# RMS-norm sum of squares pre-added on the Vector engine in groups of four chunks, with the SBUF layout repacked to make room

A Trainium2 kernel in raw Bass for eight cores, reviewed for correctness before it was run.

## The reference

~~~python
import jax, jax.numpy as jnp
from jax import lax
import numpy as np
D_MODEL = 1024
BATCH = 8
SEQ = 8192
DEPTH = 2
CHUNK = 64
GMLP_BLOCK = 128
A_HEADS = 4
A_HEAD_DIM = 128
D_A = A_HEADS * A_HEAD_DIM
B_GROUPS = 4
D_B = 512
CONV_WIDTH = 3
D_FF = 2816
N_BRANCH = 2
D_IN = 2 * D_A + 3 * D_B + N_BRANCH * D_MODEL
RMS_EPS = 1e-6
LN_EPS = 1e-5
kernel_name = "hybrid_gmlp_shortconv_gated_encoder"
def rms_norm(x, g):
    xf = x.astype(jnp.float32)
    y = xf * lax.rsqrt(jnp.mean(xf * xf, axis=-1, keepdims=True) + RMS_EPS)
    return (y * g.astype(jnp.float32)).astype(x.dtype)
def layer_norm(x, g, b):
    xf = x.astype(jnp.float32)
    mu = jnp.mean(xf, axis=-1, keepdims=True)
    var = jnp.mean(jnp.square(xf - mu), axis=-1, keepdims=True)
    y = (xf - mu) * lax.rsqrt(var + LN_EPS)
    return (y * g.astype(jnp.float32) + b.astype(jnp.float32)).astype(x.dtype)
def causal_dwconv(x, w):
    k, c = w.shape
    return lax.conv_general_dilated(
        x, w[:, None, :].astype(x.dtype), window_strides=(1,), padding=[(k - 1, 0)],
        dimension_numbers=("NWC", "WIO", "NWC"), feature_group_count=c)
def spatial_mask():
    idx = jnp.arange(GMLP_BLOCK) // CHUNK
    return idx[None, :] <= idx[:, None]
def gmlp_branch(u, v, ln_g, ln_b, w_s, b_s, mask):
    bsz, s, _ = u.shape
    u = jax.nn.gelu(u)
    v = layer_norm(jax.nn.gelu(v), ln_g, ln_b)
    vb = v.reshape(bsz, s // GMLP_BLOCK, GMLP_BLOCK, A_HEADS, A_HEAD_DIM)
    w_m = jnp.where(mask[None], w_s, jnp.zeros((), w_s.dtype))
    f = jnp.einsum("hij,bnjhd->bnihd", w_m, vb) + b_s.T[None, None, :, :, None]
    return u * f.reshape(bsz, s, D_A)
def setup_inputs(seed: int = 0) -> dict:
    key = jax.random.key(seed)
    ks = jax.random.split(key, 20)
    n = jax.random.normal
    f32 = jnp.float32
    return {
        "x": n(ks[0], (BATCH, SEQ, D_MODEL), f32),
        "norm1_g": 1.0 + 0.02 * n(ks[1], (DEPTH, D_MODEL), f32),
        "w_in": n(ks[2], (DEPTH, D_MODEL, D_IN), f32) * D_MODEL ** -0.5,
        "b_gate": 0.02 * n(ks[3], (DEPTH, N_BRANCH * D_MODEL), f32),
        "gmlp_ln_g": 1.0 + 0.02 * n(ks[4], (DEPTH, D_A), f32),
        "gmlp_ln_b": 0.02 * n(ks[5], (DEPTH, D_A), f32),
        "w_spatial": n(ks[6], (DEPTH, A_HEADS, GMLP_BLOCK, GMLP_BLOCK), f32) * (0.5 * GMLP_BLOCK ** -0.5),
        "b_spatial": 1.0 + 0.02 * n(ks[7], (DEPTH, A_HEADS, GMLP_BLOCK), f32),
        "w_shortconv": n(ks[8], (DEPTH, CONV_WIDTH, D_B), f32) * CONV_WIDTH ** -0.5,
        "w_branch": n(ks[9], (DEPTH, N_BRANCH, D_A, D_MODEL), f32) * D_A ** -0.5,
        "w_out": n(ks[10], (DEPTH, D_MODEL, D_MODEL), f32) * D_MODEL ** -0.5,
        "norm2_g": 1.0 + 0.02 * n(ks[11], (DEPTH, D_MODEL), f32),
        "w_ffn_up": n(ks[12], (DEPTH, D_MODEL, 2 * D_FF), f32) * D_MODEL ** -0.5,
        "w_ffn_conv": n(ks[13], (DEPTH, CONV_WIDTH, D_FF), f32) * CONV_WIDTH ** -0.5,
        "b_ffn_conv": 0.02 * n(ks[14], (DEPTH, D_FF), f32),
        "w_ffn_down": n(ks[15], (DEPTH, D_FF, D_MODEL), f32) * D_FF ** -0.5,
        "final_g": 1.0 + 0.02 * n(ks[16], (D_MODEL,), f32),
    }
def reference(x, norm1_g, w_in, b_gate, gmlp_ln_g, gmlp_ln_b, w_spatial, b_spatial,
              w_shortconv, w_branch, w_out, norm2_g, w_ffn_up, w_ffn_conv, b_ffn_conv,
              w_ffn_down, final_g):
    mask = spatial_mask()
    cuts = [D_A, 2 * D_A, 2 * D_A + D_B, 2 * D_A + 2 * D_B, 2 * D_A + 3 * D_B,
            2 * D_A + 3 * D_B + D_MODEL]
    for l in range(DEPTH):
        h = rms_norm(x, norm1_g[l])
        z = h @ w_in[l]
        u, v, bg, cg, hb, ga, gb = jnp.split(z, cuts, axis=-1)
        y_a = gmlp_branch(u, v, gmlp_ln_g[l], gmlp_ln_b[l], w_spatial[l], b_spatial[l], mask)
        y_b = bg * causal_dwconv(cg * hb, w_shortconv[l])
        g_a = jax.nn.sigmoid(ga + b_gate[l, :D_MODEL])
        g_b = jax.nn.sigmoid(gb + b_gate[l, D_MODEL:])
        merged = g_a * (y_a @ w_branch[l, 0]) + g_b * (y_b @ w_branch[l, 1])
        x = x + merged @ w_out[l]
        h = rms_norm(x, norm2_g[l])
        up = h @ w_ffn_up[l]
        gate, val = up[..., :D_FF], up[..., D_FF:]
        gate = causal_dwconv(gate, w_ffn_conv[l]) + b_ffn_conv[l]
        x = x + (jax.nn.silu(gate) * val) @ w_ffn_down[l]
    return rms_norm(x, final_g)
~~~

## The kernel before

This version passed the check below.

~~~python
import contextlib
import numpy as np
import concourse.bass as bass
import concourse.mybir as mybir
from concourse.bass_utils import run_bass_kernel_spmd
F32 = mybir.dt.float32
BF16 = mybir.dt.bfloat16
AF = mybir.ActivationFunctionType
ALU = mybir.AluOpType
D = 1024
DA = 512
DFF = 2816
DIN = 4608
DEPTH = 2
T = 512
NCH = 8
NFF = 22
NSCR = 5
NSQ = 3
NDN = 4
RMS_EPS = 1e-6
LN_EPS = 1e-5
LS = 136
O_N1G, O_BG, O_LNG, O_WSC, O_N2G, O_WFC, O_BFC = 0, 8, 24, 28, 40, 48, 114
O_FG = 2 * LS
NS = O_FG + 8
A_NAMES = ["G0", "G1", "G2", "G3", "G4", "G5", "G7", "PA0", "PB0", "G6", "G8", "PA1", "PB1", "WO0", "WO1"]
A_SIZE = [2048 if n[0] == "P" else 4096 for n in A_NAMES]
A_OFF = [sum(A_SIZE[:i]) for i in range(len(A_NAMES))]
A_TOT = sum(A_SIZE)
NUP = 11
UP_SZ = 4096
U_TOT = NUP * UP_SZ
DN_SZ = NFF * 128
D_TOT = NCH * DN_SZ
class Buf:
    __slots__ = ("name", "w", "rd", "rd_dma", "lo", "hi", "alias")
    def __init__(self, name, lo=0, hi=0):
        self.name = name
        self.w = None
        self.rd = {}
        self.rd_dma = []
        self.lo = lo
        self.hi = hi
        self.alias = None
class Op:
    __slots__ = ("eng", "fn", "deps", "sig", "need", "dma")
class Prog:
    ENGS = ("pe", "act", "dve", "pool", "sp")
    def __init__(self):
        self.q = {e: [] for e in self.ENGS}
        self.dma_cnt = {}
        self.last_dma = {}
        self.final = []
        self.placed = []
    def buf(self, name, lo=0, hi=0):
        b = Buf(name, lo, hi)
        if hi > lo:
            self.placed.append(b)
        return b
    def aliases(self, b):
        if b.alias is None:
            b.alias = [a for a in self.placed if a is not b and a.lo < b.hi and b.lo < a.hi]
        return b.alias
    def add(self, eng, fn, rd=(), wr=(), dma=None):
        op = Op()
        op.eng = eng
        op.fn = fn
        op.need = False
        op.dma = dma
        op.sig = None
        deps = []
        for b in rd:
            if b.w is not None:
                deps.append(b.w)
        for b in wr:
            if b.w is not None:
                deps.append(b.w)
            deps.extend(b.rd.values())
            deps.extend(b.rd_dma)
            for a in self.aliases(b):
                if a.w is not None:
                    deps.append(a.w)
                deps.extend(a.rd.values())
                deps.extend(a.rd_dma)
                a.w = None
                a.rd = {}
                a.rd_dma = []
        if dma is not None and dma in self.last_dma:
            deps.append(self.last_dma[dma])
        seen = set()
        dl = []
        for d in deps:
            if id(d) in seen:
                continue
            seen.add(id(d))
            if eng == "pe" and d.eng == "pe" and d.dma is None:
                continue
            dl.append(d)
            d.need = True
        op.deps = dl
        for b in wr:
            b.w = op
            b.rd = {}
            b.rd_dma = []
        for b in rd:
            if dma is not None:
                b.rd_dma.append(op)
            else:
                b.rd[eng] = op
        if dma is not None:
            self.dma_cnt[dma] = self.dma_cnt.get(dma, 0) + 16
            op.sig = (dma, self.dma_cnt[dma])
            op.need = True
            self.last_dma[dma] = op
        self.q[eng].append(op)
        return op
    def emit(self, block, sems):
        for e in ("pe", "act", "dve", "pool"):
            cnt = 0
            for op in self.q[e]:
                if op.dma is None and op.need:
                    cnt += 1
                    op.sig = (e, cnt)
        def run(e, eng):
            waited = {}
            for op in self.q[e]:
                need = {}
                for d in op.deps:
                    sname, val = d.sig
                    if val > need.get(sname, 0):
                        need[sname] = val
                for sname, val in need.items():
                    if waited.get(sname, 0) >= val:
                        continue
                    eng.wait_ge(sems[sname], val)
                    waited[sname] = val
                ins = op.fn(eng)
                if op.dma is not None:
                    ins.then_inc(sems[op.dma], 16)
                elif op.need:
                    ins.then_inc(sems[e], 1)
            for (fe, sname) in self.final:
                if fe == e:
                    eng.wait_ge(sems[sname], self.dma_cnt[sname])
        @block.tensor
        def _(t):
            run("pe", t)
        @block.scalar
        def _(s):
            run("act", s)
        @block.vector
        def _(v):
            run("dve", v)
        @block.gpsimd
        def _(g):
            run("pool", g)
        @block.sync
        def _(sp):
            run("sp", sp)
class Ring:
    def __init__(self, items):
        self.items = items
        self.i = 0
    def get(self):
        b, ap = self.items[self.i % len(self.items)]
        self.i += 1
        return b, ap
def build(S):
    NT = S // T
    nc = bass.Bass("TRN2", target_bir_lowering=False)
    P = Prog()
    x_d = nc.dram_tensor("x", [NT, 128, NCH * T], F32, kind="ExternalInput")
    o_d = nc.dram_tensor("out", [NT, 128, NCH * T], F32, kind="ExternalOutput")
    wa_d = nc.dram_tensor("w_mix", [DEPTH, 128, A_TOT], F32, kind="ExternalInput")
    wu_d = nc.dram_tensor("w_up", [DEPTH, 128, U_TOT], F32, kind="ExternalInput")
    wd_d = nc.dram_tensor("w_down", [DEPTH, 128, D_TOT], F32, kind="ExternalInput")
    sm_d = nc.dram_tensor("smalls", [128, NS], F32, kind="ExternalInput")
    wmt_d = nc.dram_tensor("wmt", [128, DEPTH * 4 * 128], F32, kind="ExternalInput")
    lnb_d = nc.dram_tensor("lnb", [1, DEPTH * DA], F32, kind="ExternalInput")
    bsr_d = nc.dram_tensor("bsr", [1, DEPTH * DA], F32, kind="ExternalInput")
    dn_d = nc.dram_tensor("dnscratch", [DEPTH, NCH, 128, DN_SZ], BF16)
    xm_d = [nc.dram_tensor("xmid%d" % i, [NT, 128, NCH * T], F32) for i in range(3)]
    with contextlib.ExitStack() as es:
        arena = es.enter_context(nc.sbuf_tensor("arena", [128, 53140], F32))
        base = nc.sbuf_base - 53140 * 4
        cur = {"o": 0}
        def at(name, shape, dt, off):
            return nc.alloc_sbuf_tensor_at(name, [128] + list(shape), dt, offset=base + off)
        def take(name, shape, dt, nb, n=1):
            off = cur["o"]
            cur["o"] += -(-nb // 32) * 32
            return at(name, shape, dt, off), off
        Z = 106496 + 40992
        wA = at("wA", [A_TOT], BF16, 0)
        wU = at("wU", [U_TOT], BF16, 0)
        wD = at("wD", [NDN, DN_SZ], BF16, U_TOT * 2)
        o = A_TOT * 2
        vns = at("vns", [4, T], BF16, o)
        V_OFF = o
        o += 4096
        yas = at("yas", [4, T], BF16, o)
        YA_OFF = o
        o += 4096
        ybs = at("ybs", [4, T], BF16, o)
        YB_OFF = o
        o += 4096
        gu = at("gu", [4, T], F32, o)
        GU_OFF = o
        o += 8192
        gv = at("gv", [4, T], F32, o)
        mgs = at("mgs", [NCH, T], BF16, o)
        GV_OFF = o
        o += 8192
        hs1 = at("hs1", [NCH, T], BF16, o)
        HS1_OFF = o
        o += 8192
        PB_ST = (T + 2) * 4
        pbs = at("pbs", [2, T + 2], F32, o)
        PB_OFF = o
        o += 2 * PB_ST
        assert o <= Z, (o, Z)
        o = (U_TOT + NDN * DN_SZ) * 2
        acts = at("acts", [NFF, T], BF16, o)
        AC_OFF = o
        o += NFF * T * 2
        gbs = at("gbs", [3, T + 2], F32, o)
        GB_OFF = o
        o += 3 * PB_ST
        assert o <= Z
        cur["o"] = Z
        xs, X_OFF = take("xs", [2, NCH, T], F32, 2 * NCH * T * 4)
        hs0, HS0_OFF = take("hs0", [NCH, T], BF16, NCH * T * 2)
        scr, SC_OFF = take("scr", [NSCR, T], F32, NSCR * T * 4)
        sqs, SQ_OFF = take("sqs", [NSQ, T], BF16, NSQ * T * 2)
        rstd_sb, RS_OFF = take("rstd_sb", [T], F32, T * 4)
        sm, _ = take("sm", [NS], F32, NS * 4)
        wmt_b, _ = take("wmt_b", [DEPTH * 4, 128], BF16, DEPTH * 4 * 256)
        cst, _ = take("cst", [DEPTH * 4, 128], F32, DEPTH * 4 * 512)
        ones_b, _ = take("ones_b", [128], BF16, 256)
        halo_b, _ = take("halo_b", [4, 2], F32, 32)
        halo_g, _ = take("halo_g", [NFF, 2], F32, NFF * 8)
        stats, _ = take("stats", [4, 6], F32, 96)
        mv, _ = take("mv", [4, 2], F32, 32)
        sd4, _ = take("sd4", [4], F32, 16)
        rs4, _ = take("rs4", [4], F32, 16)
        nm4, _ = take("nm4", [4], F32, 16)
        assert cur["o"] <= 53140 * 4, cur["o"]
        wm_f = at("wm_f", [DEPTH * 4, 128], F32, X_OFF + 16384)
        lnb_bc = at("lnb_bc", [DEPTH * DA], F32, X_OFF + 16384 + 4096)
        bsr = at("bsr", [DEPTH * DA], F32, X_OFF + 16384 + 8192)
        ones_f = at("ones_f", [128], F32, X_OFF + 16384 + 12288)
        psb = [es.enter_context(nc.psum_tensor("ps%d" % i, [128, T], F32)) for i in range(8)]
        NW = 8
        sem_names = ["pe", "act", "dve", "pool"] + ["d_m%d" % i for i in range(4)] + \
                    ["d_w%d" % i for i in range(NW)] + ["d_n%d" % i for i in range(NDN)] + \
                    ["d_x%d%d" % (b, h) for b in range(2) for h in range(NCH)] + \
                    ["d_s%d%d" % (b, q) for b in range(2) for q in range(4)]
        sems = {n: es.enter_context(nc.semaphore(n)) for n in sem_names}
        block = es.enter_context(nc.Block())
        cnt = {"w": 0}
        B_const = P.buf("const")
        B_cst = P.buf("cst")
        B_x = [[P.buf("x%d_%d" % (b, c), X_OFF + b * 16384 + c * 2048, X_OFF + b * 16384 + (c + 1) * 2048)
                for c in range(NCH)] for b in range(2)]
        B_stg = P.buf("stg", X_OFF + 16384, X_OFF + 16384 + 12800)
        B_hs = [[P.buf("h%d_%d" % (j, c), off + c * 1024, off + (c + 1) * 1024) for c in range(NCH)]
                for j, off in ((0, HS0_OFF), (1, HS1_OFF))]
        hs = [hs0, hs1]
        B_gu = [P.buf("gu%d" % c, GU_OFF + c * 2048, GU_OFF + (c + 1) * 2048) for c in range(4)]
        B_gv = [P.buf("gv%d" % c, GV_OFF + c * 2048, GV_OFF + (c + 1) * 2048) for c in range(4)]
        B_mg = [P.buf("mg%d" % c, GV_OFF + c * 1024, GV_OFF + (c + 1) * 1024) for c in range(NCH)]
        B_vn = [P.buf("vn%d" % c, V_OFF + c * 1024, V_OFF + (c + 1) * 1024) for c in range(4)]
        B_ya = [P.buf("ya%d" % c, YA_OFF + c * 1024, YA_OFF + (c + 1) * 1024) for c in range(4)]
        B_yb = [P.buf("yb%d" % c, YB_OFF + c * 1024, YB_OFF + (c + 1) * 1024) for c in range(4)]
        B_act = [P.buf("ac%d" % c, AC_OFF + c * 1024, AC_OFF + (c + 1) * 1024) for c in range(NFF)]
        B_wa = [P.buf("wa%d" % i, 2 * A_OFF[i], 2 * (A_OFF[i] + A_SIZE[i])) for i in range(len(A_NAMES))]
        B_wu = [P.buf("wu%d" % i, 2 * i * UP_SZ, 2 * (i + 1) * UP_SZ) for i in range(NUP)]
        B_wd = [P.buf("wd%d" % i, 2 * (U_TOT + i * DN_SZ), 2 * (U_TOT + (i + 1) * DN_SZ)) for i in range(NDN)]
        B_dnd = [[P.buf("dnd%d_%d" % (l, c)) for c in range(NCH)] for l in range(DEPTH)]
        B_xm = [[[P.buf("xm%d_%d_%d" % (i, n, q)) for q in range(4)] for n in range(NT)] for i in range(3)]
        B_halo_b = [P.buf("hb%d" % i) for i in range(4)]
        B_halo_g = [P.buf("hg%d" % i) for i in range(NFF)]
        B_st = P.buf("stats")
        B_rstd = P.buf("rstd")
        R_ps = Ring([(P.buf("ps%d" % i), psb[i]) for i in range(7)])
        B_ss = P.buf("ss")
        ps_ss = psb[7]
        R_scr = Ring([(P.buf("scr%d" % i), scr[:, i, :]) for i in range(NSCR)])
        R_sq = Ring([(P.buf("sq%d" % i), sqs[:, i, :]) for i in range(NSQ)])
        def two(nm, t, off, n):
            return Ring([((P.buf("%s%d" % (nm, i), off + i * PB_ST + 8, off + (i + 1) * PB_ST),
                           P.buf("%sh%d" % (nm, i), off + i * PB_ST, off + i * PB_ST + 8)), t[:, i, :])
                         for i in range(n)])
        R_pb = two("pb", pbs, PB_OFF, 2)
        R_gb = two("gb", gbs, GB_OFF, 3)
        def smc(col):
            return sm[:, col:col + 1]
        def mm(out_ap, lhsT, rhs, start, stop, rd, wr):
            P.add("pe", lambda e: e.matmul(out_ap, lhsT=lhsT, rhs=rhs, start=start, stop=stop), rd=rd, wr=wr)
        def act_fn(out_ap, in_ap, func, rd, wr, scale=None, bias=None):
            kw = {}
            if scale is not None:
                kw["scale"] = scale
            if bias is not None:
                kw["bias"] = bias
            P.add("act", lambda e: e.activation(out=out_ap, in_=in_ap, func=func, **kw), rd=rd, wr=wr)
        def stt(out_ap, in0, scalar, in1, op0, op1, rd, wr):
            P.add("dve", lambda e: e.scalar_tensor_tensor(out=out_ap, in0=in0, scalar=scalar, in1=in1,
                                                          op0=op0, op1=op1), rd=rd, wr=wr)
        def tt(out_ap, in0, in1, op, rd, wr, eng="dve"):
            P.add(eng, lambda e: e.tensor_tensor(out=out_ap, in0=in0, in1=in1, op=op), rd=rd, wr=wr)
        def cp(out_ap, in_ap, rd, wr):
            P.add("dve", lambda e: e.tensor_copy(out=out_ap, in_=in_ap), rd=rd, wr=wr)
        def dma(eng, out_ap, in_ap, sem, rd, wr):
            P.add(eng, lambda e: e.dma_start(out=out_ap, in_=in_ap), rd=rd, wr=wr, dma=sem)
        PH = [("A", 0), ("F", 0), ("A", 1), ("F", 1)]
        NG = 4 * NT
        def wdma(out_ap, in_ap, wr, rd=()):
            dma("pool", out_ap, in_ap, "d_w%d" % (cnt["w"] % NW), rd, wr)
            cnt["w"] += 1
        def load_wA(l, i, rd=()):
            wdma(wA[:, A_OFF[i]:A_OFF[i] + A_SIZE[i]], wa_d.ap()[l, :, A_OFF[i]:A_OFF[i] + A_SIZE[i]], [B_wa[i]], rd)
        def load_wU(l, i):
            wdma(wU[:, i * UP_SZ:(i + 1) * UP_SZ], wu_d.ap()[l, :, i * UP_SZ:(i + 1) * UP_SZ], [B_wu[i]])
        def cast_wD(l, c):
            wdma(dn_d.ap()[l, c, :, :], wd_d.ap()[l, :, c * DN_SZ:(c + 1) * DN_SZ], [B_dnd[l][c]])
        def src_tile(ph, n):
            if ph == 0:
                return x_d, None
            return xm_d[ph - 1], B_xm[ph - 1][n]
        def load_x(g, parts=2):
            ph, n = g // NT, g % NT
            b = g % 2
            d, bufs = src_tile(ph, n)
            w = NCH // parts
            for h in range(parts):
                c0 = h * w
                rd = [] if bufs is None else bufs[c0 // 2:(c0 + w + 1) // 2]
                dma("sp", xs[:, b, c0:c0 + w, :].rearrange("p c t -> p (c t)"),
                    d.ap()[n, :, c0 * T:(c0 + w) * T], "d_x%d%d" % (b, h), rd, B_x[b][c0:c0 + w])
        def store_x(g, q):
            ph, n = g // NT, g % NT
            b = g % 2
            if ph == 3:
                d, wr = o_d, []
            else:
                d, wr = xm_d[ph], [B_xm[ph][n][q]]
            dma("sp", d.ap()[n, :, 2 * q * T:2 * (q + 1) * T],
                xs[:, b, 2 * q:2 * q + 2, :].rearrange("p c t -> p (c t)"), "d_s%d%d" % (b, q),
                B_x[b][2 * q:2 * q + 2], wr)
        nst = {"n": 0, "pend": []}
        def norm_sq(g, c):
            b = g % 2
            qb, qap = R_sq.get()
            act_fn(qap, xs[:, b, c, :], AF.Square, rd=[B_x[b][c]], wr=[qb])
            nst["pend"].append((qb, qap))
        def norm_sum(k=1):
            for _ in range(k):
                qb, qap = nst["pend"].pop(0)
                i = nst["n"]
                mm(ps_ss[:], ones_b[:], qap, i == 0, i == NCH - 1, rd=[qb, B_const], wr=[B_ss])
                nst["n"] = (i + 1) % NCH
        def norm_rstd():
            assert nst["n"] == 0 and not nst["pend"]
            act_fn(rstd_sb[:], ps_ss[:], AF.Sqrt, rd=[B_ss], wr=[B_rstd], scale=1.0 / D, bias=RMS_EPS)
            P.add("dve", lambda e: e.reciprocal(out=rstd_sb[:], in_=rstd_sb[:]), rd=[B_rstd], wr=[B_rstd])
        def gcol(g):
            k, l = PH[g // NT]
            return l * LS + (O_N1G if k == "A" else O_N2G)
        def hsel(g):
            return (g % 2) if PH[g // NT][0] == "A" else 0
        def norm_apply(g, c):
            b, j = g % 2, hsel(g)
            stt(hs[j][:, c, :], xs[:, b, c, :], smc(gcol(g) + c), rstd_sb[:], ALU.mult, ALU.mult,
                rd=[B_x[b][c], B_rstd, B_const], wr=[B_hs[j][c]])
        def residual(g, c, pb_, pap):
            b = g % 2
            tt(xs[:, b, c, :], xs[:, b, c, :], pap[:], ALU.add, rd=[B_x[b][c], pb_], wr=[B_x[b][c]])
        def aw(name):
            i = A_NAMES.index(name)
            return B_wa[i], A_OFF[i]
        def stage_U(g):
            j = hsel(g)
            wb, wo = aw("G0")
            for c in range(4):
                pb_, pap = R_ps.get()
                for k in range(NCH):
                    mm(pap[:], wA[:, wo + k * 512 + c * 128: wo + k * 512 + (c + 1) * 128], hs[j][:, k, :],
                       k == 0, k == NCH - 1, rd=[wb, B_hs[j][k]], wr=[pb_])
                act_fn(gu[:, c, :], pap[:], AF.Gelu_apprx_tanh, rd=[pb_], wr=[B_gu[c]])
        def stage_OUT(g):
            wbs = [aw("WO0"), aw("WO1")]
            for c in range(NCH):
                wb, wo = wbs[c // 4]
                cc = c % 4
                pb_, pap = R_ps.get()
                for k in range(NCH):
                    mm(pap[:], wA[:, wo + k * 512 + cc * 128: wo + k * 512 + (cc + 1) * 128], mgs[:, k, :],
                       k == 0, k == NCH - 1, rd=[wb, B_mg[k]], wr=[pb_])
                residual(g, c, pb_, pap)
                if c % 2 == 1:
                    store_x(g, c // 2)
        def stage_V(g):
            j = hsel(g)
            wb, wo = aw("G1")
            for b in range(4):
                pb_, pap = R_ps.get()
                for k in range(NCH):
                    mm(pap[:], hs[j][:, k, b * 128:(b + 1) * 128], wA[:, wo + k * 512: wo + (k + 1) * 512],
                       k == 0, k == NCH - 1, rd=[wb, B_hs[j][k]], wr=[pb_])
                act_fn(gv[:, b, :], pap[:], AF.Gelu_apprx_tanh, rd=[pb_], wr=[B_gv[b]])
                P.add("dve", lambda e, b=b: e.bn_stats(out=stats[:, b, :], in_=gv[:, b, :]),
                      rd=[B_gv[b]], wr=[B_st])
                P.add("dve", lambda e, b=b: e.bn_aggr(out=mv[:, b, :], in_=stats[:, b, :]),
                      rd=[B_st], wr=[B_st])
        def ln_finalize():
            act_fn(sd4[:], mv[:, :, 1], AF.Sqrt, rd=[B_st], wr=[B_st], bias=LN_EPS)
            P.add("dve", lambda e: e.reciprocal(out=rs4[:], in_=sd4[:]), rd=[B_st], wr=[B_st])
            stt(nm4[:], mv[:, :, 0], -1.0, rs4[:], ALU.mult, ALU.mult, rd=[B_st], wr=[B_st])
            for b in range(4):
                act_fn(vns[:, b, :], gv[:, b, :], AF.Identity, rd=[B_gv[b], B_st], wr=[B_vn[b]],
                       scale=rs4[:, b:b + 1], bias=nm4[:, b:b + 1])
        def spatial(l):
            so = l * LS
            for hd in range(4):
                pb_, pap = R_ps.get()
                for b in range(4):
                    mm(pap[:, b * 128:(b + 1) * 128], vns[:, b, hd * 128:(hd + 1) * 128],
                       wmt_b[:, l * 4 + hd, :], True, True, rd=[B_vn[b], B_cst], wr=[pb_])
                p3 = pap[:].rearrange("p (b i) -> p b i", b=4)
                cb = cst[:, l * 4 + hd, :].unsqueeze(1).broadcast_to([128, 4, 128])
                stt(p3, p3, smc(so + O_LNG + hd), cb, ALU.mult, ALU.add, rd=[pb_, B_const, B_cst], wr=[pb_])
                tt(yas[:, hd, :], pap[:], gu[:, hd, :], ALU.mult, rd=[pb_, B_gu[hd]], wr=[B_ya[hd]])
        def conv_chunk(g, l, c, after):
            so = l * LS
            j = hsel(g)
            pbB, papB = R_ps.get()
            pbC, papC = R_ps.get()
            pbH, papH = R_ps.get()
            for gi, (nm, pb_, pap_) in enumerate((("G3", pbC, papC), ("G4", pbH, papH), ("G2", pbB, papB))):
                wb_, wo_ = aw(nm)
                for k in range(NCH):
                    mm(pap_[:], wA[:, wo_ + k * 512 + c * 128: wo_ + k * 512 + (c + 1) * 128], hs[j][:, k, :],
                       k == 0, k == NCH - 1, rd=[wb_, B_hs[j][k]], wr=[pb_])
                after(c * 3 + gi)
            csb, csap = R_scr.get()
            act_fn(csap, papC[:], AF.Copy, rd=[pbC], wr=[csb])
            (qb, qh), qap = R_pb.get()
            hb = B_halo_b[c]
            cp(qap[:, 0:2], halo_b[:, c, :], [hb], [qh])
            tt(qap[:, 2:T + 2], csap, papH[:], ALU.mult, rd=[csb, pbH], wr=[qb])
            act_fn(halo_b[:, c, :], qap[:, T:T + 2], AF.Copy, rd=[qb], wr=[hb])
            ab, aap = R_scr.get()
            act_fn(aap, qap[:, 2:T + 2], AF.Copy, rd=[qb, B_const], wr=[ab], scale=smc(so + O_WSC + 8 + c))
            stt(aap, qap[:, 1:T + 1], smc(so + O_WSC + 4 + c), aap, ALU.mult, ALU.add,
                rd=[qb, qh, ab, B_const], wr=[ab])
            stt(aap, qap[:, 0:T], smc(so + O_WSC + c), aap, ALU.mult, ALU.add,
                rd=[qb, qh, ab, B_const], wr=[ab])
            tt(ybs[:, c, :], aap, papB[:], ALU.mult, rd=[ab, pbB], wr=[B_yb[c]])
        def last_sums():
            norm_sum(2)
            norm_rstd()
        def gates_mm(g, l, c, between=None):
            so = l * LS
            j = hsel(g)
            grp, cc = c // 4, c % 4
            wga, oga = aw("G%d" % (5 + grp))
            wgb, ogb = aw("G%d" % (7 + grp))
            res = []
            for (w_, o_, bc) in ((wga, oga, 0), (wgb, ogb, 8)):
                pb_, pap = R_ps.get()
                for k in range(NCH):
                    mm(pap[:], wA[:, o_ + k * 512 + cc * 128: o_ + k * 512 + (cc + 1) * 128], hs[j][:, k, :],
                       k == 0, k == NCH - 1, rd=[w_, B_hs[j][k]], wr=[pb_])
                if between is not None and bc == 0:
                    between()
                sb_, sap = R_scr.get()
                act_fn(sap, pap[:], AF.Sigmoid, rd=[pb_, B_const], wr=[sb_], bias=smc(so + O_BG + bc + c))
                res.append((sb_, sap))
            return res
        def branch_mm(c, sg):
            grp, cc = c // 4, c % 4
            ps = []
            for (nm, ys, By) in (("PA%d" % grp, yas, B_ya), ("PB%d" % grp, ybs, B_yb)):
                w_, o_ = aw(nm)
                pb_, pap = R_ps.get()
                for k in range(4):
                    mm(pap[:], wA[:, o_ + k * 512 + cc * 128: o_ + k * 512 + (cc + 1) * 128], ys[:, k, :],
                       k == 0, k == 3, rd=[w_, By[k]], wr=[pb_])
                ps.append((pb_, pap))
            for (sb_, sap), (pb_, pap) in zip(sg, ps):
                tt(sap, sap, pap[:], ALU.mult, rd=[sb_, pb_], wr=[sb_])
            tt(mgs[:, c, :], sg[0][1], sg[1][1], ALU.add, rd=[sg[0][0], sg[1][0]], wr=[B_mg[c]])
        def tile_A(g):
            k, l = PH[g // NT]
            n = g % NT
            nxt = g + 1
            stage_U(g)
            if n > 0:
                stage_OUT(g - 1)
            if g == 0:
                stage_V(g)
                init_consts()
                load_x(nxt)
            else:
                load_x(nxt)
                stage_V(g)
            def after(gi):
                if 6 <= gi <= 11:
                    norm_sum()
                if 4 <= gi <= 11:
                    norm_sq(nxt, gi - 4)
            for c in range(4):
                conv_chunk(g, l, c, after)
                if c == 0:
                    ln_finalize()
                if c == 2:
                    spatial(l)
            sg = gates_mm(g, l, 0, last_sums)
            apply_at = {1: (0,), 2: (1, 2), 3: (3,), 4: (4, 5), 5: (6,), 6: (7,)}
            for c in range(NCH):
                nsg = gates_mm(g, l, c + 1) if c + 1 < NCH else None
                branch_mm(c, sg)
                for a in apply_at.get(c, ()):
                    norm_apply(nxt, a)
                sg = nsg
            if n == NT - 1:
                stage_OUT(g)
        def tile_F(g):
            k, l = PH[g // NT]
            so = l * LS
            n = g % NT
            nxt = g + 1 if g + 1 < NG else None
            last = g // NT == 3
            j = hsel(g)
            st8 = {}
            def s1(c):
                i, jj = c // 2, c % 2
                wb_, wo_ = B_wu[i], i * UP_SZ
                pg, apg = R_ps.get()
                pv, apv = R_ps.get()
                for (pb_, ap_, off) in ((pg, apg, 0), (pv, apv, 256)):
                    for kk in range(NCH):
                        mm(ap_[:], wU[:, wo_ + kk * 512 + off + jj * 128: wo_ + kk * 512 + off + (jj + 1) * 128],
                           hs[j][:, kk, :], kk == 0, kk == NCH - 1, rd=[wb_, B_hs[j][kk]], wr=[pb_])
                (gb_, gh_), gap = R_gb.get()
                hg = B_halo_g[c]
                cp(gap[:, 0:2], halo_g[:, c, :], [hg], [gh_])
                act_fn(gap[:, 2:T + 2], apg[:], AF.Copy, rd=[pg], wr=[gb_])
                act_fn(halo_g[:, c, :], apg[:, T - 2:T], AF.Copy, rd=[pg, gh_], wr=[hg])
                ab, aap = R_scr.get()
                act_fn(aap, apg[:], AF.Identity, rd=[pg, B_const], wr=[ab],
                       scale=smc(so + O_WFC + 2 * NFF + c), bias=smc(so + O_BFC + c))
                st8[c] = (gb_, gh_, gap, ab, aap, pv, apv)
            def s2(c):
                gb_, gh_, gap, ab, aap, pv, apv = st8[c]
                stt(aap, gap[:, 1:T + 1], smc(so + O_WFC + NFF + c), aap, ALU.mult, ALU.add,
                    rd=[gb_, gh_, ab, B_const], wr=[ab])
                stt(aap, gap[:, 0:T], smc(so + O_WFC + c), aap, ALU.mult, ALU.add,
                    rd=[gb_, gh_, ab, B_const], wr=[ab])
                act_fn(aap, aap, AF.Silu, rd=[ab], wr=[ab])
            def s3(c):
                gb_, gh_, gap, ab, aap, pv, apv = st8[c]
                tt(acts[:, c, :], aap, apv[:], ALU.mult, rd=[ab, pv], wr=[B_act[c]])
                del st8[c]
            for it in range(NFF + 2):
                if it < NFF:
                    s1(it)
                    if nxt is not None:
                        if it == 10:
                            load_x(nxt)
                        if 14 <= it <= 21:
                            norm_sq(nxt, it - 14)
                        if 16 <= it <= 21:
                            norm_sum()
                    if last and n > 0:
                        if it == 0:
                            norm_sum(2)
                        if it == 1:
                            norm_rstd()
                        if 2 <= it <= 9:
                            final_apply(g - 1, it - 2)
                            if it % 2 == 1:
                                store_x(g - 1, it // 2 - 1)
                if 0 <= it - 1 < NFF:
                    s2(it - 1)
                if 0 <= it - 2 < NFF:
                    s3(it - 2)
            HEAD = 3
            KS = 17
            pend = []
            def dn_group(c, k0, k1, pb_, pap, slot):
                for kk in range(k0, k1):
                    mm(pap[:], wD[:, slot, kk * 128:(kk + 1) * 128], acts[:, kk, :],
                       kk == 0, kk == NFF - 1, rd=[B_wd[slot], B_act[kk]], wr=[pb_])
            def dn_end(c, pb_, pap, slot):
                residual(g, c, pb_, pap)
                load_dn()
                if last:
                    norm_sq(g, c)
                    if c >= 2:
                        norm_sum()
                elif c % 2 == 1:
                    store_x(g, c // 2)
                if nxt is not None:
                    norm_apply(nxt, c)
            slots = [dn["acq"] + c for c in range(NCH)]
            dn["acq"] += NCH
            for c in range(HEAD):
                pb_, pap = R_ps.get()
                pend.append((c, pb_, pap, slots[c] % NDN))
                dn_group(c, 0, KS, pb_, pap, slots[c] % NDN)
                if c == 0 and nxt is not None:
                    norm_sum(2)
                    norm_rstd()
            for (c, pb_, pap, s_) in pend:
                dn_group(c, KS, NFF, pb_, pap, s_)
                dn_end(c, pb_, pap, s_)
            for c in range(HEAD, NCH):
                pb_, pap = R_ps.get()
                dn_group(c, 0, NFF, pb_, pap, slots[c] % NDN)
                dn_end(c, pb_, pap, slots[c] % NDN)
            if last and nxt is None:
                norm_sum(2)
                norm_rstd()
                for q in range(4):
                    final_apply(g, 2 * q)
                    final_apply(g, 2 * q + 1)
                    store_x(g, q)
        def final_apply(g, c):
            b = g % 2
            stt(xs[:, b, c, :], xs[:, b, c, :], smc(O_FG + c), rstd_sb[:], ALU.mult, ALU.mult,
                rd=[B_x[b][c], B_rstd, B_const], wr=[B_x[b][c]])
        dn = {"acq": 0, "ld": 0}
        NDQ = DEPTH * NT * NCH
        def load_dn():
            q = dn["ld"]
            if q >= NDQ:
                return
            dn["ld"] += 1
            l, c, s_ = q // (NT * NCH), q % NCH, q % NDN
            if q % (NT * NCH) < NDN and q > 0 and not dn.get("ok"):
                dn["ld"] -= 1
                return
            dma("sp", wD[:, s_, :], dn_d.ap()[l, c, :, :], "d_n%d" % s_, [B_dnd[l][c]], [B_wd[s_]])
        def first_dn(l):
            dn["ok"] = True
            assert dn["ld"] == l * NT * NCH
            for _ in range(NDN):
                load_dn()
            dn["ok"] = False
        def init_consts():
            P.add("dve", lambda e: e.memset(wm_f[64:128, :, 0:64], 0.0), rd=[B_stg], wr=[B_stg])
            P.add("dve", lambda e: e.tensor_copy(out=wmt_b[:], in_=wm_f[:]), rd=[B_stg], wr=[B_cst])
            for l in range(DEPTH):
                pb_, pap = R_ps.get()
                for hd in range(4):
                    a = l * 4 + hd
                    mm(pap[:, hd * 128:(hd + 1) * 128],
                       lnb_bc[:, l * DA + hd * 128: l * DA + (hd + 1) * 128], wm_f[:, a, :], True, False,
                       rd=[B_stg], wr=[pb_])
                    mm(pap[:, hd * 128:(hd + 1) * 128], ones_f[0:1, :],
                       bsr[0:1, l * DA + hd * 128: l * DA + (hd + 1) * 128], False, True,
                       rd=[B_stg], wr=[pb_])
                P.add("act", lambda e, l=l, pap=pap: e.activation(
                    out=cst[:, l * 4:(l + 1) * 4, :],
                    in_=pap[:].rearrange("p (a i) -> p a i", a=4), func=AF.Copy), rd=[pb_], wr=[B_cst])
        dma("sp", sm[:], sm_d.ap()[:, :], "d_m0", (), [B_const])
        load_x(0, parts=8)
        for i in range(len(A_NAMES)):
            load_wA(0, i, [B_x[0][4]] if i == 0 else ())
        P.add("dve", lambda e: e.memset(ones_b[:], 1.0), wr=[B_const])
        P.add("dve", lambda e: e.memset(ones_f[:], 1.0), wr=[B_stg])
        P.add("dve", lambda e: e.memset(halo_b[:], 0.0), wr=B_halo_b)
        P.add("dve", lambda e: e.memset(halo_g[:], 0.0), wr=B_halo_g)
        dma("sp", wm_f[:].rearrange("p a i -> p (a i)"), wmt_d.ap()[:, :], "d_m1", (), [B_stg])
        dma("sp", lnb_bc[:], lnb_d.ap()[0:1, :].broadcast_to([128, DEPTH * DA]), "d_m2", (), [B_stg])
        dma("sp", bsr[0:1, :], bsr_d.ap()[:, :], "d_m3", (), [B_stg])
        for c in range(NCH):
            norm_sq(0, c)
            norm_sum()
        norm_rstd()
        for c in range(NCH):
            norm_apply(0, c)
        for g in range(NG):
            ph, n = g // NT, g % NT
            kind, l = PH[ph]
            if n == 0 and ph >= 2:
                if kind == "A":
                    P.add("dve", lambda e: e.memset(halo_b[:], 0.0), wr=B_halo_b)
                else:
                    P.add("dve", lambda e: e.memset(halo_g[:], 0.0), wr=B_halo_g)
            if kind == "A":
                tile_A(g)
            else:
                tile_F(g)
            if n == 2 and ph == 0:
                for ll in range(DEPTH):
                    for c in range(NCH):
                        cast_wD(ll, c)
            if n == NT - 1 and ph < 3:
                if kind == "A":
                    for i in range(NUP):
                        load_wU(l, i)
                    first_dn(l)
                else:
                    for i in range(len(A_NAMES)):
                        load_wA(l + 1, i)
        for b in range(2):
            for q in range(4):
                P.final.append(("sp", "d_s%d%d" % (b, q)))
        P.emit(block, sems)
    return nc
def _cols(v):
    return np.ascontiguousarray(v.reshape(-1, 128).T)
def _taps(w):
    k, m = w.shape
    n = m // 128
    return np.ascontiguousarray(w.reshape(k, n, 128).transpose(2, 0, 1).reshape(128, k * n))
def _smalls(inp):
    parts = []
    for l in range(DEPTH):
        parts += [_cols(inp["norm1_g"][l]), _cols(inp["b_gate"][l]), _cols(inp["gmlp_ln_g"][l]),
                  _taps(inp["w_shortconv"][l]), _cols(inp["norm2_g"][l]), _taps(inp["w_ffn_conv"][l]),
                  _cols(inp["b_ffn_conv"][l])]
    parts.append(_cols(inp["final_g"]))
    sm = np.ascontiguousarray(np.concatenate(parts, axis=1).astype(np.float32))
    assert sm.shape == (128, NS), sm.shape
    return sm
def _rows(w):
    k, m = w.shape
    return w.reshape(k // 128, 128, m).transpose(1, 0, 2).reshape(128, -1)
def _mix(inp, l):
    win, wbr, wo = inp["w_in"][l], inp["w_branch"][l], inp["w_out"][l]
    parts = []
    for n in A_NAMES:
        if n[0] == "G":
            i = int(n[1:])
            parts.append(_rows(win[:, i * 512:(i + 1) * 512]))
        elif n[0] == "P":
            i = int(n[2:])
            parts.append(_rows(wbr[0 if n[1] == "A" else 1][:, i * 512:(i + 1) * 512]))
        else:
            i = int(n[2:])
            parts.append(_rows(wo[:, i * 512:(i + 1) * 512]))
    return np.concatenate(parts, axis=1)
def _up(w):
    parts = []
    for i in range(NUP):
        piece = np.concatenate([w[:, i * 256:(i + 1) * 256], w[:, DFF + i * 256:DFF + (i + 1) * 256]], axis=1)
        parts.append(_rows(piece))
    return np.concatenate(parts, axis=1)
def _down(w):
    return np.concatenate([_rows(w[:, c * 128:(c + 1) * 128]) for c in range(NCH)], axis=1)
_NC_CACHE = {}
def kernel(**inputs):
    inp = {k: np.asarray(v) for k, v in inputs.items()}
    x = inp["x"]
    Bsz, S, _ = x.shape
    assert Bsz == 8 and S % T == 0
    NT = S // T
    if S not in _NC_CACHE:
        _NC_CACHE[S] = build(S)
    nc = _NC_CACHE[S]
    shared = {
        "w_mix": np.ascontiguousarray(np.stack([_mix(inp, l) for l in range(DEPTH)])),
        "w_up": np.ascontiguousarray(np.stack([_up(inp["w_ffn_up"][l]) for l in range(DEPTH)])),
        "w_down": np.ascontiguousarray(np.stack([_down(inp["w_ffn_down"][l]) for l in range(DEPTH)])),
        "smalls": _smalls(inp),
        "wmt": np.ascontiguousarray(inp["w_spatial"].transpose(3, 0, 1, 2).reshape(128, DEPTH * 4 * 128)),
        "lnb": np.ascontiguousarray(inp["gmlp_ln_b"].reshape(1, DEPTH * DA)),
        "bsr": np.ascontiguousarray(inp["b_spatial"].reshape(1, DEPTH * DA)),
    }
    in_maps = []
    for b in range(8):
        m = dict(shared)
        m["x"] = np.ascontiguousarray(
            x[b].T.reshape(NCH, 128, NT, T).transpose(2, 1, 0, 3).reshape(NT, 128, NCH * T))
        in_maps.append(m)
    res = run_bass_kernel_spmd(nc, in_maps, core_ids=list(range(8)))
    out = np.stack([
        np.asarray(r["out"]).reshape(NT, 128, NCH, T).transpose(0, 3, 2, 1).reshape(S, D)
        for r in res.results], axis=0)
    return out.astype(np.float32, copy=False)
~~~

## The change

Each RMS norm used eight ones-matrix matmuls to sum squared activations across partitions. The change squares each chunk into an fp32 ring, adds four chunks together on the Vector engine, and rounds once to bf16, so that only two matmuls per tile are left on TensorE. The start-up norm and the tail of the last tile keep a direct path for lower latency. Space for the new fp32 buffers comes from a shorter `sqs` ring, from placing `vns` and `yas` at one offset, and from a slightly larger arena.

~~~diff
--- before.py
+++ after.py
@@ -15,9 +15,9 @@
 T = 512
 NCH = 8
 NFF = 22
 NSCR = 5
-NSQ = 3
+NSQ = 2
 NDN = 4
 RMS_EPS = 1e-6
 LN_EPS = 1e-5
 LS = 136
@@ -181,25 +181,24 @@
     bsr_d = nc.dram_tensor("bsr", [1, DEPTH * DA], F32, kind="ExternalInput")
     dn_d = nc.dram_tensor("dnscratch", [DEPTH, NCH, 128, DN_SZ], BF16)
     xm_d = [nc.dram_tensor("xmid%d" % i, [NT, 128, NCH * T], F32) for i in range(3)]
     with contextlib.ExitStack() as es:
-        arena = es.enter_context(nc.sbuf_tensor("arena", [128, 53140], F32))
-        base = nc.sbuf_base - 53140 * 4
+        arena = es.enter_context(nc.sbuf_tensor("arena", [128, 53200], F32))
+        base = nc.sbuf_base - 53200 * 4
         cur = {"o": 0}
         def at(name, shape, dt, off):
             return nc.alloc_sbuf_tensor_at(name, [128] + list(shape), dt, offset=base + off)
         def take(name, shape, dt, nb, n=1):
             off = cur["o"]
             cur["o"] += -(-nb // 32) * 32
             return at(name, shape, dt, off), off
-        Z = 106496 + 40992
+        Z = 106496 + 36896
         wA = at("wA", [A_TOT], BF16, 0)
         wU = at("wU", [U_TOT], BF16, 0)
         wD = at("wD", [NDN, DN_SZ], BF16, U_TOT * 2)
         o = A_TOT * 2
         vns = at("vns", [4, T], BF16, o)
         V_OFF = o
-        o += 4096
         yas = at("yas", [4, T], BF16, o)
         YA_OFF = o
         o += 4096
         ybs = at("ybs", [4, T], BF16, o)
@@ -226,14 +225,16 @@
         o += NFF * T * 2
         gbs = at("gbs", [3, T + 2], F32, o)
         GB_OFF = o
         o += 3 * PB_ST
-        assert o <= Z
+        Z = max(Z, o)
         cur["o"] = Z
         xs, X_OFF = take("xs", [2, NCH, T], F32, 2 * NCH * T * 4)
         hs0, HS0_OFF = take("hs0", [NCH, T], BF16, NCH * T * 2)
         scr, SC_OFF = take("scr", [NSCR, T], F32, NSCR * T * 4)
         sqs, SQ_OFF = take("sqs", [NSQ, T], BF16, NSQ * T * 2)
+        sqf, SQF_OFF = take("sqf", [2, T], F32, 2 * T * 4)
+        sqa, SQA_OFF = take("sqa", [T], F32, T * 4)
         rstd_sb, RS_OFF = take("rstd_sb", [T], F32, T * 4)
         sm, _ = take("sm", [NS], F32, NS * 4)
         wmt_b, _ = take("wmt_b", [DEPTH * 4, 128], BF16, DEPTH * 4 * 256)
         cst, _ = take("cst", [DEPTH * 4, 128], F32, DEPTH * 4 * 512)
@@ -244,9 +245,9 @@
         mv, _ = take("mv", [4, 2], F32, 32)
         sd4, _ = take("sd4", [4], F32, 16)
         rs4, _ = take("rs4", [4], F32, 16)
         nm4, _ = take("nm4", [4], F32, 16)
-        assert cur["o"] <= 53140 * 4, cur["o"]
+        assert cur["o"] <= 53200 * 4, cur["o"]
         wm_f = at("wm_f", [DEPTH * 4, 128], F32, X_OFF + 16384)
         lnb_bc = at("lnb_bc", [DEPTH * DA], F32, X_OFF + 16384 + 4096)
         bsr = at("bsr", [DEPTH * DA], F32, X_OFF + 16384 + 8192)
         ones_f = at("ones_f", [128], F32, X_OFF + 16384 + 12288)
@@ -286,8 +287,10 @@
         R_ps = Ring([(P.buf("ps%d" % i), psb[i]) for i in range(7)])
         B_ss = P.buf("ss")
         ps_ss = psb[7]
         R_scr = Ring([(P.buf("scr%d" % i), scr[:, i, :]) for i in range(NSCR)])
+        R_sqf = Ring([(P.buf("sqf%d" % i), sqf[:, i, :]) for i in range(2)])
+        B_sqa = P.buf("sqa")
         R_sq = Ring([(P.buf("sq%d" % i), sqs[:, i, :]) for i in range(NSQ)])
         def two(nm, t, off, n):
             return Ring([((P.buf("%s%d" % (nm, i), off + i * PB_ST + 8, off + (i + 1) * PB_ST),
                            P.buf("%sh%d" % (nm, i), off + i * PB_ST, off + i * PB_ST + 8)), t[:, i, :])
@@ -348,20 +351,35 @@
                 d, wr = xm_d[ph], [B_xm[ph][n][q]]
             dma("sp", d.ap()[n, :, 2 * q * T:2 * (q + 1) * T],
                 xs[:, b, 2 * q:2 * q + 2, :].rearrange("p c t -> p (c t)"), "d_s%d%d" % (b, q),
                 B_x[b][2 * q:2 * q + 2], wr)
-        nst = {"n": 0, "pend": []}
-        def norm_sq(g, c):
+        nst = {"n": 0, "pend": [], "part": None}
+        def norm_sq(g, c, direct=False):
             b = g % 2
-            qb, qap = R_sq.get()
-            act_fn(qap, xs[:, b, c, :], AF.Square, rd=[B_x[b][c]], wr=[qb])
-            nst["pend"].append((qb, qap))
-        def norm_sum(k=1):
-            for _ in range(k):
+            if direct:
+                qb, qap = R_sq.get()
+                act_fn(qap, xs[:, b, c, :], AF.Square, rd=[B_x[b][c]], wr=[qb])
+                nst["pend"].append((qb, qap))
+                return
+            fb, fap = R_sqf.get()
+            act_fn(fap, xs[:, b, c, :], AF.Square, rd=[B_x[b][c]], wr=[fb])
+            if c % 4 == 0:
+                nst["part"] = (fb, fap)
+                return
+            ib, iap = nst["part"]
+            if c % 4 == 3:
+                qb, qap = R_sq.get()
+                tt(qap, iap, fap, ALU.add, rd=[ib, fb], wr=[qb])
+                nst["pend"].append((qb, qap))
+            else:
+                tt(sqa[:], iap, fap, ALU.add, rd=[ib, fb], wr=[B_sqa])
+                nst["part"] = (B_sqa, sqa[:])
+        def norm_sum(k=1, last=False):
+            for i in range(k):
                 qb, qap = nst["pend"].pop(0)
-                i = nst["n"]
-                mm(ps_ss[:], ones_b[:], qap, i == 0, i == NCH - 1, rd=[qb, B_const], wr=[B_ss])
-                nst["n"] = (i + 1) % NCH
+                end = last and i == k - 1
+                mm(ps_ss[:], ones_b[:], qap, nst["n"] == 0, end, rd=[qb, B_const], wr=[B_ss])
+                nst["n"] = 0 if end else nst["n"] + 1
         def norm_rstd():
             assert nst["n"] == 0 and not nst["pend"]
             act_fn(rstd_sb[:], ps_ss[:], AF.Sqrt, rd=[B_ss], wr=[B_rstd], scale=1.0 / D, bias=RMS_EPS)
             P.add("dve", lambda e: e.reciprocal(out=rstd_sb[:], in_=rstd_sb[:]), rd=[B_rstd], wr=[B_rstd])
@@ -458,9 +476,9 @@
             stt(aap, qap[:, 0:T], smc(so + O_WSC + c), aap, ALU.mult, ALU.add,
                 rd=[qb, qh, ab, B_const], wr=[ab])
             tt(ybs[:, c, :], aap, papB[:], ALU.mult, rd=[ab, pbB], wr=[B_yb[c]])
         def last_sums():
-            norm_sum(2)
+            norm_sum(2, True)
             norm_rstd()
         def gates_mm(g, l, c, between=None):
             so = l * LS
             j = hsel(g)
@@ -506,10 +524,8 @@
             else:
                 load_x(nxt)
                 stage_V(g)
             def after(gi):
-                if 6 <= gi <= 11:
-                    norm_sum()
                 if 4 <= gi <= 11:
                     norm_sq(nxt, gi - 4)
             for c in range(4):
                 conv_chunk(g, l, c, after)
@@ -571,13 +587,11 @@
                         if it == 10:
                             load_x(nxt)
                         if 14 <= it <= 21:
                             norm_sq(nxt, it - 14)
-                        if 16 <= it <= 21:
-                            norm_sum()
                     if last and n > 0:
                         if it == 0:
-                            norm_sum(2)
+                            norm_sum(2, True)
                         if it == 1:
                             norm_rstd()
                         if 2 <= it <= 9:
                             final_apply(g - 1, it - 2)
@@ -597,11 +611,11 @@
             def dn_end(c, pb_, pap, slot):
                 residual(g, c, pb_, pap)
                 load_dn()
                 if last:
-                    norm_sq(g, c)
-                    if c >= 2:
-                        norm_sum()
+                    norm_sq(g, c, nxt is None and c >= 4)
+                    if nxt is None and c >= 5:
+                        norm_sum(2 if c == 5 else 1)
                 elif c % 2 == 1:
                     store_x(g, c // 2)
                 if nxt is not None:
                     norm_apply(nxt, c)
@@ -611,9 +625,9 @@
                 pb_, pap = R_ps.get()
                 pend.append((c, pb_, pap, slots[c] % NDN))
                 dn_group(c, 0, KS, pb_, pap, slots[c] % NDN)
                 if c == 0 and nxt is not None:
-                    norm_sum(2)
+                    norm_sum(2, True)
                     norm_rstd()
             for (c, pb_, pap, s_) in pend:
                 dn_group(c, KS, NFF, pb_, pap, s_)
                 dn_end(c, pb_, pap, s_)
@@ -621,9 +635,9 @@
                 pb_, pap = R_ps.get()
                 dn_group(c, 0, NFF, pb_, pap, slots[c] % NDN)
                 dn_end(c, pb_, pap, slots[c] % NDN)
             if last and nxt is None:
-                norm_sum(2)
+                norm_sum(1, True)
                 norm_rstd()
                 for q in range(4):
                     final_apply(g, 2 * q)
                     final_apply(g, 2 * q + 1)
@@ -677,10 +691,10 @@
         dma("sp", wm_f[:].rearrange("p a i -> p (a i)"), wmt_d.ap()[:, :], "d_m1", (), [B_stg])
         dma("sp", lnb_bc[:], lnb_d.ap()[0:1, :].broadcast_to([128, DEPTH * DA]), "d_m2", (), [B_stg])
         dma("sp", bsr[0:1, :], bsr_d.ap()[:, :], "d_m3", (), [B_stg])
         for c in range(NCH):
-            norm_sq(0, c)
-            norm_sum()
+            norm_sq(0, c, True)
+            norm_sum(1, c == NCH - 1)
         norm_rstd()
         for c in range(NCH):
             norm_apply(0, c)
         for g in range(NG):
~~~

## The check

The check is the build for the chip, then a run in the instruction-level simulator with its race detector on. The run must end, and the outputs must be finite and agree with the reference within bounds. The ways it can end:

A. it passes
B. a data race: two accesses to the same memory (SBUF, PSUM or DRAM) that nothing orders, a PSUM bank conflict among them
C. a semaphore race: a wait that different increments can meet, or an increment or clear that is not ordered with a wait and can change what the wait sees
D. deadlock or hang: instructions wait on each other for ever, whether the build finds the cycle, the simulator stops, or the run times out
E. NaN or inf turns up in an output or on the way
F. wrong values: finite, but they differ from the reference by more than the check allows
G. a read of memory that was never written or still holds another tile's data, or an access out of bounds
H. the build refuses the kernel: no space, an operand or instruction that the hardware rules do not allow, or a check of the builder such as low-precision accumulation
I. the chip stops the program with an error

## The review, before the run

**Space.** `A_TOT*2` is 106496. The mixer buffers above it now take 4096 (`vns`/`yas`) + 4096 + 3·8192 + 4112 = 36880, within 36896. The FFN side ends at 112640 + 22528 + 6168 = 141336, so `Z` stays 143392. Adding every `take` ends at exactly 212800 = 53200·4, so the assert holds. The Trainium skill's SBUF page leaves about 208 KiB per partition, so very little remains for anything else. This is tight but plausible.

**New norm buffers.** `sqf` has two slots. Chunk 2 reuses chunk 0's slot, and the Square carries a dependency on the `tt` that read it. `sqa` is updated in place on one engine with tracked dependencies. Every op depends only on ops added earlier and queues are in order, so no cycle is possible. Safe.

**Sum counts.** The start-up path has eight direct entries, with stop on `c == NCH - 1`. Ordinary tiles have two entries and `norm_sum(2, True)`. The last tile has 1 + 4 entries and sums 2+1+1+1 = 5. The `nst["n"]` assert holds everywhere.

**`vns` over `yas` (least trusted).** `V_OFF` and `YA_OFF` are now equal, so `B_vn[c]` and `B_ya[c]` cover the same 1024 bytes. `vns` is indexed by token block, while `yas` is indexed by head. In `spatial`, head `hd` reads `vns[:, b, hd * 128:(hd + 1) * 128]` for all four blocks. It then writes all of `yas[:, hd, :]`. Head 0's product therefore covers block 0, whose columns 128–511 heads 1–3 have yet to read.

The tracker does not repair this:
- At head 0, `tt(yas[:, hd, :], pap[:], gu[:, hd, :], ...)` takes the alias `B_vn[0]`. It waits for that buffer's ACT writer and its latest PE reader, which is head 0's own matmul.
- It then sets `a.w = None` and clears the readers.
- Head 1's matmul lists `B_vn[0]` in `rd`, finds `b.w is None`, and gets no wait on the DVE write.
- The DVE write was queued before head 1's matmuls existed, so it does not wait for them either.
- The PSUM ring gives no indirect edge. Head 1 takes a different bank, last used by conv work before `spatial`, so PE never waits on head 0's `tt`.

PE reads bytes 256–511 of block 0 while DVE may write bytes 0–1023, with no semaphore between them. The same holds for heads 2 and 3 on block 0, head 2 on block 1, and so on. It starts at tile 0 and repeats in every mixer tile. An added wait would not rescue it, because a matmul after the write would read `yas` data. The old separate 4096 bytes were needed.

**`sqs` with `NSQ = 2` in the last tile.** `dn_end` calls `norm_sq` before `norm_sum`, and the first `norm_sum` comes at c = 5. The gets are: c = 3 slot p (the sum of chunks 0–3), c = 4 slot 1−p, c = 5 slot p again. The Square of chunk 5 overwrites the four-chunk sum before its matmul is queued. The accumulation becomes x4² + 2·x5² + x6² + x7². That is about 5/8 of the true sum, so the last tile's output is about 1.26 times too large. The accesses are ordered through the WAW and RAW dependencies, so this is a plain wrong value. It arises only in the final tile, long after the overlap in `spatial`.

**Other points.** `ln_finalize` in the next tile rewrites `B_vn` and waits on `branch_mm`'s readers of `B_ya` through the alias. `B_wd` and `B_wu` overlaps are still tracked by intervals. `ps_ss` is written and read through `B_ss`. The fp32 partial sums are more precise than before. All bytes read by the new code are written first.

Two faults remain open. The unordered PE read against the DVE write comes first, and the race detector should report it.

A 2%, B 80%, C 1%, D 1%, E 1%, F 11%, G 1%, H 2%, I 1%
Forecast: B

## The result

The version failed with a data race.

~~~text
RaceCondition: Single-core race (core 0)
WRITE(yas_47) without proper synchronization with prior op READ(vns_46) which is PE instruction #165, but this WRITE is only synchronized with PE instructions through #164.
Prior Instruction I-282 :  PE Matmult out=[dt.float32@ps6_set:[[512, 128], [1, 128]]] in=[dt.bfloat16@wmt_b_64_set+128:[[1024, 128], [1, 128]], dt.bfloat16@vns_46_set+128:[[2048, 128], [1, 128]]] start_tensor_calc=True stop_tensor_calc=True tile_size=(128, 128) tile_position=(0, 0) 
Current Instruction I-44833 : DVE TensorTensor out=[dt.bfloat16@yas_47_set:[[2048, 128], [1, 512]]] in=[dt.float32@ps5_set:[[512, 128], [1, 512]], dt.float32@gu_49_set:[[2048, 128], [1, 512]]] op=AluOpType.mult  update:S[dve]++1
~~~

## The repair

A later version passed the same check. Against the failing version:

~~~diff
--- before.py
+++ after.py
@@ -441,11 +441,14 @@
                        scale=rs4[:, b:b + 1], bias=nm4[:, b:b + 1])
         def spatial(l):
             so = l * LS
+            ps = []
             for hd in range(4):
                 pb_, pap = R_ps.get()
                 for b in range(4):
                     mm(pap[:, b * 128:(b + 1) * 128], vns[:, b, hd * 128:(hd + 1) * 128],
                        wmt_b[:, l * 4 + hd, :], True, True, rd=[B_vn[b], B_cst], wr=[pb_])
+                ps.append((pb_, pap))
+            for hd, (pb_, pap) in enumerate(ps):
                 p3 = pap[:].rearrange("p (b i) -> p b i", b=4)
                 cb = cst[:, l * 4 + hd, :].unsqueeze(1).broadcast_to([128, 4, 128])
                 stt(p3, p3, smc(so + O_LNG + hd), cb, ALU.mult, ALU.add, rd=[pb_, B_const, B_cst], wr=[pb_])
@@ -613,8 +616,8 @@
                 load_dn()
                 if last:
                     norm_sq(g, c, nxt is None and c >= 4)
-                    if nxt is None and c >= 5:
-                        norm_sum(2 if c == 5 else 1)
+                    if nxt is None and c >= 4:
+                        norm_sum(1)
                 elif c % 2 == 1:
                     store_x(g, c // 2)
                 if nxt is not None:
~~~

## Which parts matter

Each of these was run through the same check:

- only the part of the repair at lines 444 to 444 (from `for hd in range(4):`) of the failing version: failed with a data race, as before
- only the part of the repair at lines 616 to 617 (from `if nxt is None and c >= 5:`) of the failing version: failed with a data race, as before
- the repair without its part at lines 449 to 449 (from `p3 = pap[:].rearrange("p (b i) -> p b i", b=4)`) of the failing version: failed with a data race, as before
- the repair without its part at lines 616 to 617 (from `if nxt is None and c >= 5:`) of the failing version: gave wrong values ("output 0 (8, 8192, 1024): relative error 6.748e-02 (under 2e-2 is asked for); farthest at (2, 8161, 131): -6.6444549560546875 for -5.013289928436279")

## Why

**The shared bytes.** The change removes the `o += 4096` after `V_OFF = o`, so `vns` and `yas` start at the same offset. `vns` is laid out by token block and `yas` by head. In `spatial`, every head reads a 128-column slice of all four blocks through `vns[:, b, hd * 128:(hd + 1) * 128]`. Head `hd` then writes the whole 512-column row `yas[:, hd, :]`, which is block `hd` of `vns`. Head 0's product therefore covers columns of block 0 that heads 1 to 3 have not yet read.

**The two accesses in the message.**
- The read has `vns_46_set+128`, `wmt_b_64_set+128` and `ps6`. That is block 0, head 1, layer 0.
- The write goes to row 0 of `yas`, with `ps5` and row 0 of `gu`. That is head 0's `tt`.
- Up to `spatial` in tile 0, PE issues 8 start-up sums, 32 matmuls in `stage_U`, 32 in `stage_V`, 16 in `init_consts` and 9·8 = 72 in three `conv_chunk` calls, 160 in all.
- Head 0 is then #161 to #164, and head 1's first matmul is #165.
- The bank ring agrees. There are 4 + 4 + 2 + 9 = 19 gets before `spatial`, and 19 mod 7 = 5.

**Why nothing orders them.** Head 0's `stt` waits for the last writer of its bank, #164. The `tt` that follows takes its alias dependency from `B_vn[0].rd`, which then holds only #161. So DVE knows PE through #164, as the message says. Head 1's matmul did not yet exist in the tracker when the write was added.

In the other direction, the alias loop has already set `a.w = None` on `B_vn[0]`. `add` consults `aliases` only for `wr`, so #165's read gets no edge to the write.

**The repair.** The new `spatial` queues all sixteen matmuls first, keeping the four banks in `ps`. A second loop then runs the `stt` and `tt` of each head. When `yas[:, hd, :]` is written, the last PE reader of `B_vn[hd]` is head 3's matmul on block `hd`, and PE completes in order. That single wait therefore covers every read of the block, and all reads precede the overwrite in program order. This cures the race and leaves the overlap in place. Four of the seven ring banks are held at once.

**What the part runs decide.**
- The repair without its part at line 449, which holds `ps.append` and the new loop, fails with the race as before. The part at line 444 alone, which creates the list, does not help.
- The part at lines 616 to 617 alone also leaves the race.
- The repair without lines 616 to 617 gives wrong values and no race report. The `spatial` parts together therefore suffice for the race, and lines 616 to 617 have nothing to do with it.

**The second fault.** Lines 616 to 617 cure a separate error. With `NSQ = 2`, the Square of chunk 5 overwrote the sum of chunks 0 to 3 before its matmul was queued. The sum then held five chunk squares instead of eight, a factor of about √(8/5) ≈ 1.26. The farthest value, at position 8161 and so inside the last tile, is 6.644/5.013 ≈ 1.33 times too large. With `c >= 4` and `norm_sum(1)`, each slot is consumed before its reuse, and the count stays 4 + 1 = 5.

**Not settled.** The tool message shows one race. The matching overlaps of later heads and tiles follow from the code. Restoring the separate 4096 bytes for `vns` was not run.

## On a chip

It could do harm on a chip: the Trainium skill's architecture overview says that engines run in parallel and that unsynchronised access to the same memory is a real hazard, so if DVE's write lands first, PE would multiply `yas` data in place of `vns`. That the semaphores leave this order open follows from the code; no chip run is shown, so how often it would happen is not known.

## The review in hindsight

The forecast was right, and the message names the pair it described: head 0's write against head 1's read of block 0. The deciding step was comparing the two index orders (`vns` by block, `yas` by head) and then following `a.w = None` through `add`, which showed that neither side gets an edge. Checking the bank ring closed the one indirect route.

The second fault was also called correctly: the run without lines 616 to 617 gave wrong values, farthest off at a position in the last tile.

One statement was too strong: "The old separate 4096 bytes were needed." That holds for the interleaved loop with the waits that this tracker emits. The passing version keeps the shared offset and queues every matmul before the first write. The remark that "An added wait would not rescue it" is true of a wait on the matmul's side. A wait on the DVE side, for head 3's matmuls, does rescue it, and that wait is what the new loop makes the tracker emit: the order within the PE queue and within the DVE queue is the same in both versions.

## What to carry to other kernels

When two buffers are given the same bytes, compare the axes they are indexed by: a write to one row may cover data that later trips still need, even if each trip looks self-contained. Check what a dependency tracker knows at the moment the write is added; a reader queued later is invisible to it, and a tracker that clears the alias's writer and looks up aliases only for writes gives that reader no edge. Adding all readers to the tracker before the first overwriting write, so that the write waits for the last of them, can make the overlap sound without more space. When a ring is shortened, count gets against consumers on every special path, because a slot reused too early can be fully ordered and still give wrong values.
